# A change to a kernel

A Trainium2 kernel in Tile. Each change is traced through the code before it is run; then its result is given, and at the end why.

## The reference

~~~python
import math
import jax, jax.numpy as jnp
from jax import lax
import numpy as np
D_MODEL = 1024
BATCH = 1
SEQ = 1024
DEPTH = 2
D_BRANCH = D_MODEL
S5_GROUP = 16
S5_GROUPS = D_BRANCH // S5_GROUP
S5_STATE = 64
S5_DT_MIN = 1e-3
S5_DT_MAX = 1e-1
POOL_WINDOWS = (2, 4, 8, 16)
POOL_GROUP = D_BRANCH // len(POOL_WINDOWS)
CONV_EXPAND = 2
D_CONV = CONV_EXPAND * D_MODEL
CONV_WIDTH = 3
N_EVEN = (DEPTH + 1) // 2
N_ODD = DEPTH // 2
RMS_EPS = 1e-6
kernel_name = "hybrid_s5_pool_shortconv_trunk"
def rmsnorm(x, g):
    xf = x.astype(jnp.float32)
    return xf * lax.rsqrt(jnp.mean(xf * xf, axis=-1, keepdims=True) + RMS_EPS) * g
def _cmul(ar, ai, br, bi):
    return ar * br - ai * bi, ar * bi + ai * br
def _scan_combine(e1, e2):
    a1r, a1i, b1r, b1i = e1
    a2r, a2i, b2r, b2i = e2
    ar, ai = _cmul(a2r, a2i, a1r, a1i)
    br, bi = _cmul(a2r, a2i, b1r, b1i)
    return ar, ai, br + b2r, bi + b2i
def s5_mixer(u, a_re, a_im, log_dt, b_re, b_im, c_re, c_im, d_skip, w_glu, b_glu):
    f32 = jnp.float32
    bsz, seq, _ = u.shape
    u = u.astype(f32)
    ug = u.reshape(bsz, seq, S5_GROUPS, S5_GROUP)
    dt = jnp.exp(log_dt.astype(f32))[:, None]
    lam_re = a_re.astype(f32)
    lam_im = a_im.astype(f32)
    mag = jnp.exp(lam_re * dt)
    ang = lam_im * dt
    lb_re = mag * jnp.cos(ang)
    lb_im = mag * jnp.sin(ang)
    den = lam_re * lam_re + lam_im * lam_im
    f_re = ((lb_re - 1.0) * lam_re + lb_im * lam_im) / den
    f_im = (lb_im * lam_re - (lb_re - 1.0) * lam_im) / den
    bb_re, bb_im = _cmul(f_re[..., None], f_im[..., None],
                         b_re.astype(f32), b_im.astype(f32))
    bu_re = jnp.einsum('blgh,gph->blgp', ug, bb_re)
    bu_im = jnp.einsum('blgh,gph->blgp', ug, bb_im)
    a_r = jnp.broadcast_to(lb_re, (1, seq) + lb_re.shape)
    a_i = jnp.broadcast_to(lb_im, (1, seq) + lb_im.shape)
    _, _, s_re, s_im = lax.associative_scan(
        _scan_combine, (a_r, a_i, bu_re, bu_im), axis=1)
    y = (jnp.einsum('blgp,ghp->blgh', s_re, c_re.astype(f32))
         - jnp.einsum('blgp,ghp->blgh', s_im, c_im.astype(f32)))
    y = y.reshape(bsz, seq, D_BRANCH) + d_skip * u
    y = jax.nn.gelu(y)
    z = y @ w_glu + b_glu
    val, gate = jnp.split(z, 2, axis=-1)
    return val * jax.nn.sigmoid(gate)
def pool_mixer(u, w_pool, scale):
    bsz, seq, _ = u.shape
    uf = u.astype(jnp.float32)
    cs = jnp.cumsum(uf, axis=1)
    pos = jnp.arange(seq)
    pooled = []
    for gi, w in enumerate(POOL_WINDOWS):
        c = cs[..., gi * POOL_GROUP:(gi + 1) * POOL_GROUP]
        shifted = jnp.pad(c, ((0, 0), (w, 0), (0, 0)))[:, :seq]
        count = jnp.minimum(pos + 1, w).astype(jnp.float32)[:, None]
        pooled.append((c - shifted) / count)
    diff = jnp.concatenate(pooled, axis=-1) - uf
    diff = diff.reshape(bsz, seq, len(POOL_WINDOWS), POOL_GROUP)
    out = jnp.einsum('blgc,gcd->blgd', diff, w_pool).reshape(bsz, seq, D_BRANCH)
    return out * scale
def short_conv_mixer(h, w_in, conv_w, conv_b, w_out):
    z = h @ w_in
    x_in, b_gate, c_gate, g = jnp.split(z, 4, axis=-1)
    v = c_gate * x_in
    conv = lax.conv_general_dilated(
        v, conv_w.astype(v.dtype)[:, None, :], window_strides=(1,),
        padding=[(CONV_WIDTH - 1, 0)], dimension_numbers=('NWC', 'WIO', 'NWC'),
        feature_group_count=D_CONV) + conv_b
    y = b_gate * conv * jax.nn.silu(g)
    return y @ w_out
def setup_inputs(seed: int = 0) -> dict:
    key = jax.random.key(seed)
    ks = jax.random.split(key, 24)
    f32 = jnp.float32
    nrm = lambda k, shape, s: jax.random.normal(k, shape, f32) * s
    x = jax.random.normal(ks[0], (BATCH, SEQ, D_MODEL), f32)
    norm_g = 1.0 + nrm(ks[1], (DEPTH, D_MODEL), 0.02)
    final_g = 1.0 + nrm(ks[2], (D_MODEL,), 0.02)
    ev_w_in = nrm(ks[3], (N_EVEN, D_MODEL, 4 * D_BRANCH), D_MODEL ** -0.5)
    ev_w_out = nrm(ks[4], (N_EVEN, 2 * D_BRANCH, D_MODEL), (2 * D_BRANCH) ** -0.5)
    n_idx = jnp.arange(S5_STATE, dtype=f32)
    s5_a_re = -0.5 + nrm(ks[5], (N_EVEN, S5_GROUPS, S5_STATE), 0.01)
    s5_a_im = math.pi * n_idx + nrm(ks[6], (N_EVEN, S5_GROUPS, S5_STATE), 0.01)
    s5_log_dt = jax.random.uniform(ks[7], (N_EVEN, S5_GROUPS), f32,
                                   math.log(S5_DT_MIN), math.log(S5_DT_MAX))
    bs = (2.0 * S5_GROUP) ** -0.5
    cscale = (2.0 * S5_STATE) ** -0.5
    s5_b_re = nrm(ks[8], (N_EVEN, S5_GROUPS, S5_STATE, S5_GROUP), bs)
    s5_b_im = nrm(ks[9], (N_EVEN, S5_GROUPS, S5_STATE, S5_GROUP), bs)
    s5_c_re = nrm(ks[10], (N_EVEN, S5_GROUPS, S5_GROUP, S5_STATE), cscale)
    s5_c_im = nrm(ks[11], (N_EVEN, S5_GROUPS, S5_GROUP, S5_STATE), cscale)
    s5_d = nrm(ks[12], (N_EVEN, D_BRANCH), 1.0)
    s5_w_glu = nrm(ks[13], (N_EVEN, D_BRANCH, 2 * D_BRANCH), D_BRANCH ** -0.5)
    s5_b_glu = nrm(ks[14], (N_EVEN, 2 * D_BRANCH), 0.01)
    pool_w = nrm(ks[15], (N_EVEN, len(POOL_WINDOWS), POOL_GROUP, POOL_GROUP), POOL_GROUP ** -0.5)
    pool_scale = 1.0 + nrm(ks[16], (N_EVEN, D_BRANCH), 0.02)
    sc_w_in = nrm(ks[17], (N_ODD, D_MODEL, 4 * D_CONV), D_MODEL ** -0.5)
    sc_conv_w = nrm(ks[18], (N_ODD, CONV_WIDTH, D_CONV), CONV_WIDTH ** -0.5)
    sc_conv_b = nrm(ks[19], (N_ODD, D_CONV), 0.01)
    sc_w_out = nrm(ks[20], (N_ODD, D_CONV, D_MODEL), D_CONV ** -0.5)
    return {"x": x, "norm_g": norm_g, "final_g": final_g,
            "ev_w_in": ev_w_in, "ev_w_out": ev_w_out,
            "s5_a_re": s5_a_re, "s5_a_im": s5_a_im, "s5_log_dt": s5_log_dt,
            "s5_b_re": s5_b_re, "s5_b_im": s5_b_im, "s5_c_re": s5_c_re, "s5_c_im": s5_c_im,
            "s5_d": s5_d, "s5_w_glu": s5_w_glu, "s5_b_glu": s5_b_glu,
            "pool_w": pool_w, "pool_scale": pool_scale,
            "sc_w_in": sc_w_in, "sc_conv_w": sc_conv_w, "sc_conv_b": sc_conv_b,
            "sc_w_out": sc_w_out}
def reference(x, norm_g, final_g, ev_w_in, ev_w_out, s5_a_re, s5_a_im, s5_log_dt,
              s5_b_re, s5_b_im, s5_c_re, s5_c_im, s5_d, s5_w_glu, s5_b_glu,
              pool_w, pool_scale, sc_w_in, sc_conv_w, sc_conv_b, sc_w_out):
    out_dtype = x.dtype
    h_res = x.astype(jnp.float32)
    for layer in range(DEPTH):
        h = rmsnorm(h_res, norm_g[layer])
        if layer % 2 == 0:
            i = layer // 2
            z = h @ ev_w_in[i]
            u_a, g_a, u_b, g_b = jnp.split(z, 4, axis=-1)
            y_a = s5_mixer(u_a, s5_a_re[i], s5_a_im[i], s5_log_dt[i], s5_b_re[i], s5_b_im[i],
                           s5_c_re[i], s5_c_im[i], s5_d[i], s5_w_glu[i], s5_b_glu[i])
            y_b = pool_mixer(u_b, pool_w[i], pool_scale[i])
            y = jnp.concatenate([y_a * jax.nn.silu(g_a), y_b * jax.nn.silu(g_b)], axis=-1)
            h_res = h_res + y @ ev_w_out[i]
        else:
            i = layer // 2
            h_res = h_res + short_conv_mixer(h, sc_w_in[i], sc_conv_w[i], sc_conv_b[i], sc_w_out[i])
    return rmsnorm(h_res, final_g).astype(out_dtype)
_drawn_inputs = setup_inputs
def setup_inputs(seed=0):
    import zlib
    import numpy as np
    out = dict(_drawn_inputs(seed))
    spreads = {}
    factors = {'final_g': 21.608,
     's5_a_re': 64.0,
     's5_a_im': 41.392,
     's5_log_dt': 41.808,
     's5_b_re': 58.168,
     's5_b_im': 57.584,
     's5_c_re': 58.336,
     's5_c_im': 58.912,
     's5_b_glu': 157.475,
     'pool_scale': 53.423,
     'sc_conv_b': 25.352,
     's5_d': 2.812}
    for name, (base, spread) in spreads.items():
        noise = np.random.default_rng([zlib.crc32(name.encode()), seed]).standard_normal(out[name].shape)
        drawn = base * np.exp(spread * noise) if base else spread * noise
        out[name] = __import__('jax').numpy.asarray(drawn.astype(out[name].dtype))
    for name, factor in factors.items():
        out[name] = (out[name] * factor).astype(out[name].dtype)
    return out
~~~

## The kernel

This version passes the check below. Parts that the changes do not touch are left out, as marked.

~~~python
import math
from contextlib import ExitStack
import concourse.bass as bass
import concourse.tile as tile
from concourse import mybir
from concourse._compat import with_exitstack
F32 = mybir.dt.float32
F32R = mybir.dt.float32r
I32 = mybir.dt.int32
AF = mybir.ActivationFunctionType
ALU = mybir.AluOpType
P = 128
T = 1024
# ... lines 14 to 22 left out
def trunk(ctx: ExitStack, tc: tile.TileContext, a: dict, out: bass.AP):
# ... lines 24 to 27 left out
    wp = ctx.enter_context(tc.tile_pool(name="wp", bufs=2))
# ... lines 29 to 32 left out
    V, A, G, PE, S = nc.vector, nc.scalar, nc.gpsimd, nc.tensor, nc.sync
    LD = nc.scalar
    ctr = [0]
    def slot(tag, shape, dtype=F32):
        ctr[0] += 1
        return sp.tile(shape, dtype, tag=tag, name=f"{tag}_{ctr[0]}")
# ... lines 39 to 42 left out
    g1, g2, gf, psc, bval, bgate = (vec[:, i * 8 : i * 8 + 8] for i in range(6))
    cw = [vec[:, 48 + 16 * i : 64 + 16 * i] for i in range(3)]
    cb = vec[:, 96:112]
    def acc_tile():
        ctr[0] += 1
        return ps_acc.tile([P, T], F32, tag="acc", name=f"acc_{ctr[0]}")
# ... lines 49 to 52 left out
    def act_slot(k, shape):
        ctr[0] += 1
        return ap_.tile(shape, F32R, tag=f"a{k}", name=f"a{k}_{ctr[0]}")
# ... lines 56 to 59 left out
    def split_to(h, l, src, scale=None, e=None):
        if scale is None:
            A.activation(h, src, AF.Copy)
            (e or V).tensor_tensor(out=l, in0=src, in1=h, op=ALU.subtract)
        else:
            A.activation(h, src, AF.Copy, scale=scale)
            V.scalar_tensor_tensor(out=l, in0=src, scalar=scale, in1=h, op0=ALU.mult, op1=ALU.subtract)
# ... lines 67 to 70 left out
    def load(u):
        ctr[0] += 1
        u.raw = wp.tile([P, T], F32, tag="raw", name=f"raw_{ctr[0]}")
        LD.dma_start(u.raw[:, : u.cols], u.src)
    def wsplit(u):
        ctr[0] += 1
        u.hi = wp.tile([P, T], F32R, tag="whi", name=f"whi_{ctr[0]}")
        u.lo = wp.tile([P, T], F32R, tag="wlo", name=f"wlo_{ctr[0]}")
        c = u.cols
        split_to(u.hi[:, :c], u.lo[:, :c], u.raw[:, :c])
    def mm_k(u, acc, k, first, last, parts, wk=None):
        h, l = parts
        wk = k if wk is None else wk
        w1 = u.hi[:, wk * P : wk * P + P]
        w2 = u.lo[:, wk * P : wk * P + P]
# ... lines 86 to 104 left out
    def at(d, s, f):
        d.setdefault(s, []).append(f)
    def rms_work(sums_of, dst, n):
        nb = n // P
        def small():
            sums = sums_of()
# ... lines 111 to 133 left out
    rs = {}
# ... lines 135 to 158 left out
    LR = slot("LR", [P, 2, NG, 8])
# ... lines 160 to 177 left out
    def tt(e, o, x, y, op):
        e.tensor_tensor(out=o, in0=x, in1=y, op=op)
# ... lines 180 to 220 left out
    def s5_tables():
# ... lines 222 to 225 left out
        work = [w[:, i] for i in range(17, 21)]
# ... lines 227 to 242 left out
        A.activation(cs, ab, AF.Sin, bias=half_pi, scale=-1.0)
# ... lines 244 to 352 left out
    def s5_step(i, odd):
# ... lines 354 to 357 left out
        sh, tmp = [P, 2, 8, n], {}
# ... lines 359 to 374 left out
    def y_prep(k):
# ... lines 376 to 387 left out
        for ri in range(2):
            A.activation(Sq[64 * ri : 64 * ri + 64], s5["W"][p0, ri, g0 : g0 + 8], AF.Copy)
# ... lines 390 to 395 left out
    def y_work(k):
        def piece(q):
# ... lines 398 to 403 left out
            for i in range(4):
                g = 4 * q + i
                PE.matmul(ps[:, i * P : i * P + P], lhsT=Mi[:, 8 * (k % 2) + g], rhs=U[:, g], start=True, stop=False)
                PE.matmul(ps[:, i * P + 1 : i * P + P], lhsT=Mo[:, g], rhs=Sq[:, g, 0 : NC - 1], start=False, stop=True)
            A.activation(w, ps, AF.Square, scale=math.sqrt(0.044715))
            V.scalar_tensor_tensor(out=w, in0=w, scalar=1.0, in1=ps, op0=ALU.add, op1=ALU.mult)
            A.activation(w, w, AF.Tanh, scale=math.sqrt(2.0 / math.pi))
# ... lines 411 to 417 left out
    def evac_ua(m):
        def f(u):
            t = slot("t0", [P, T])
            tt(V, t, u.acc, rs["t"], ALU.mult)
            S.dma_start(ud[m].rearrange("p j c -> p (j c)"), t)
        return f
    def silu2(g, acc, th=None):
        th = acc if th is None else th
        tt(V, g, acc, rs["t"], ALU.mult)
        A.activation(th, g, AF.Tanh, scale=0.5)
        V.scalar_tensor_tensor(out=g, in0=th, scalar=1.0, in1=g, op0=ALU.add, op1=ALU.mult)
    def evac_ga(m):
        def f(u):
            g = slot(f"t{m % 2}", [P, T])
            silu2(g, u.acc)
            if m == 6:
                rs["sga"] = g
            else:
                S.dma_start(sgad[m], g)
# ... lines 437 to 443 left out
    def evac_ub(m):
        gi, kk = m // 2, m % 2
        def f(u):
            w = 2 << gi
            x = slot(f"t{kk}", [P, T])
            tt(V, x, u.acc, rs["t"], ALU.mult)
            cur = x
            for lv in range(gi + 1):
                o = slot(f"t{2 + lv % 2}", [P, T])
                shift_add(o, cur, 1 << lv)
                cur = o
            p = slot("t4", [P, T])
            V.scalar_tensor_tensor(out=p, in0=cur, scalar=1.0 / w, in1=x, op0=ALU.mult, op1=ALU.subtract)
            iv = invc[:, 16 * gi : 16 * gi + 16].rearrange("p (j c) -> p j c", c=2)
            pb, xb, cbk = blk(p), blk(x), blk(cur)
            tt(V, pb[:, :, 0:2], cbk[:, :, 0:2], iv, ALU.mult)
            tt(V, pb[:, :, 0:2], pb[:, :, 0:2], xb[:, :, 0:2], ALU.subtract)
            if kk == 0:
                pl["h"] = slot("td0", [P, 2, T], F32R)
                pl["l"] = slot("td1", [P, 2, T], F32R)
            split_to(pl["h"][:, kk], pl["l"][:, kk], p)
        return f
    def evac_gb(m):
        def f(u):
            g = slot(f"t{5 + m % 2}", [P, T])
            silu2(g, u.acc, slot("t7", [P, T]))
            pl["g", m % 2] = g
        return f
    def mm_pool(u, work):
        u.accs = []
        for d in range(2):
            acc = acc_tile()
# ... lines 476 to 479 left out
        def f(u):
            for d in range(2):
                m = 2 * gi + d
                y = slot("t8" if d == 0 else "t4", [P, T])
                V.scalar_tensor_tensor(out=y, in0=u.accs[d], scalar=psch[:, m : m + 1], in1=pl["g", d],
                                       op0=ALU.mult, op1=ALU.mult)
                S.dma_start(ybd[m], y)
        return f
    D_ = {}
    def fetch(name, m, tags, src):
        def f():
            t = D_[name, m] = slot(tags[m % len(tags)], [P, T])
            LD.dma_start(t, src(m))
        return f
    def evac_fb(m):
        def f(u):
            x = D_["x", m]
            tt(V, x, u.acc, x, ALU.add)
            S.dma_start(hpd[m], x)
        return f
    HB = ("LR", "C1", "B1", "B2", "C2", "t8", "K", "t7")
    H0, H1 = slice(0, 512), slice(512, T)
    PARTS = {1: ("A11", "B11"), 6: ("S2", "T2"), 7: ("S3", "T3"), 5: ("S1", "T1"),
             2: ("A12", "B21"), 4: ("A22", "T4"), 3: ("S4", "B22")}
    ORDER = (1, 6, 7, 5, 2, 4, 3)
    op_ = {}
    def op_tiles(name):
        if name in ("B11", "T2"):
            if name == "B11":
# ... lines 509 to 514 stand in the diff
            i = 2 * ("T3", "T1", "T4", "B22").index(name)
            op_[name] = (act_slot(i, [P, 4, 512]), act_slot(i + 1, [P, 4, 512]))
    def op_split(name, k, src, scale=None, e=None):
        if k == 0:
            op_tiles(name)
        h, l = op_[name]
        split_to(h[:, k], l[:, k], src, scale, e)
    wring, bring = [0], [0, [None] * 3, None]
    class Pair:
        def __init__(self, i, src, name, out, late, fetch=None):
            self.i, self.src, self.name, self.out, self.late, self.fetch = i, src, name, out, late, fetch
            self.bank, self.w, self.done = {}, {}, set()
        def load(self):
            self.raw = []
            for j in range(2):
                ctr[0] += 1
                t = slot(f"t{j}", [P, T]) if self.i % 2 else wp.tile([P, T], F32, tag="raw", name=f"raw_{ctr[0]}")
                LD.dma_start(t, self.src[j])
                self.raw.append(t)
            r0, r1 = self.raw
            self.a = {"A11": r0[:, H0], "A12": r0[:, H1], "A21": r1[:, H0], "A22": r1[:, H1]}
        def sums(self, i):
            if i not in (6, 7, 3):
                return
            a = self.a
            if i == 6:
                st = slot(f"t{2 + self.i % 2}", [P, 2, 512])
                a["S1"], a["S2"] = st[:, 0], st[:, 1]
                tt(G, a["S1"], a["A21"], a["A22"], ALU.add)
                tt(G, a["S2"], a["S1"], a["A11"], ALU.subtract)
            elif i == 7:
                a["S3"] = a["A11"]
                tt(G, a["S3"], a["A11"], a["A21"], ALU.subtract)
            else:
                a["S4"] = a["S2"]
                tt(G, a["S4"], a["A12"], a["S2"], ALU.subtract)
        def split(self, i):
            ctr[0] += 1
            t = wp.tile([P, 2, 512], F32R, tag=("whi", "wlo")[wring[0] % 2], name=f"ws_{ctr[0]}")
            wring[0] += 1
            self.w[i] = t
            split_to(t[:, 0], t[:, 1], self.a[PARTS[i][0]])
        def mm(self, i):
            r = bring[0] % 6
            if r < 3:
                bring[1][r] = acc_tile()
            j, half = bring[2][bring[0]] if bring[0] < 6 else (r % 3, r // 3)
            bank = self.bank[i] = bring[1][j][:, (H0, H1)[half]]
            bring[0] += 1
            h, l = op_[PARTS[i][1]]
            w = self.w[i]
            for k in range(4):
                w1, w2 = w[:, 0, k * P : k * P + P], w[:, 1, k * P : k * P + P]
                for j, (wt, x) in enumerate(((w1, h), (w1, l), (w2, h))):
                    PE.matmul(bank, lhsT=wt, rhs=x[:, k], start=k == 0 and j == 0, stop=k == 3 and j == 2)
        def post(self, i):
            bk = self.bank[i]
            if i == 1:
                self.o = [self.out(0), None]
                A.activation(self.o[0][:, H0], bk, AF.Copy)
            elif i == 6:
                tt(V, self.o[0][:, H1], self.o[0][:, H0], bk, ALU.add)
                if 2 in self.done:
                    self.first()
            elif i == 2:
                if 6 in self.done:
                    self.first()
            elif i == 7:
                self.o[1] = self.out(1)
                tt(V, self.o[1][:, H0], self.o[0][:, H1], bk, ALU.add)
            elif i == 5:
                tt(V, self.o[1][:, H1], self.o[1][:, H0], bk, ALU.add)
                tt(V, self.o[0][:, H1], self.o[0][:, H1], bk, ALU.add)
            elif i == 4:
                tt(V, self.o[1][:, H0], self.o[1][:, H0], bk, ALU.add)
                if self.fetch:
                    self.fetch()
            else:
                tt(V, self.o[0][:, H1], self.o[0][:, H1], bk, ALU.add)
            self.done.add(i)
# ... lines 595 to 613 stand in the diff
            if t + 2 < n:
                seq[t + 2][0].split(seq[t + 2][1])
            if t + 4 < n:
                seq[t + 4][0].sums(seq[t + 4][1])
            if t:
                q, j = seq[t - 1]
                later += q.post(j)
            for f in tail.get(t - n + 7, []):
                f()
            for f in later[:2]:
                f()
# ... lines 625 to 632 stand in the diff
        return lambda: seq[-1][0].post(seq[-1][1])
# ... lines 634 to 641 stand in the diff
            t = slot(HB[m] if j else ("t9", "t6")[m % 2], [P, T])
            if j:
                D_["ya", m] = t
            return t
        def fetch():
            D_["sga", m] = slot(f"t{4 + m % 2}", [P, T])
            LD.dma_start(D_["sga", m], sgad[m])
        def late(o):
            s, y = D_["sga", m], o[1]
            return [
                lambda: A.activation(o[0], o[0], AF.Tanh, bias=bgh[:, m : m + 1], scale=0.5),
                lambda: V.scalar_tensor_tensor(out=s, in0=o[0], scalar=1.0, in1=s, op0=ALU.add, op1=ALU.mult),
                lambda: V.scalar_tensor_tensor(out=y, in0=y, scalar=bval[:, m : m + 1], in1=s,
                                               op0=ALU.add, op1=ALU.mult),
            ]
        return Pair(m, (glu[8 + m], glu[m]), ("glu", m), out, late, fetch)
    ss2 = {}
    def evac_fa(m):
        def f(u):
            x = D_["hp", m]
            h = D_["h", m] = slot(HB[m], [P, T])
            tt(V, h, u.acc, x, ALU.add)
            S.dma_start(hrd[m], h)
            if m == 0:
                ss2["a"] = slot("t6", [P, T])
                A.activation(ss2["a"], h, AF.Square)
            else:
                q = slot(f"t{4 + m % 2}", [P, T])
                A.activation(q, h, AF.Square)
                tt(G, ss2["a"], ss2["a"], q, ALU.add)
        return f
    def fa_half(m, hs):
        u, x = units[idx["fa", m]], D_["hp", m]
        if hs is H0:
            D_["h", m] = slot(HB[m], [P, T])
            if m == 6:
                ss2["q"] = slot("t9", [P, 2, 512])
        h, q = D_["h", m], ss2["q"][:, m % 2]
        tt(V, h[:, hs], u.acc[:, hs], x[:, hs], ALU.add)
        A.activation(q, h[:, hs], AF.Square)
        if hs is H1:
            S.dma_start(hrd[m], h)
    def ss_half(m, hs):
        tt(V, ss2["a"][:, hs], ss2["a"][:, hs], ss2["q"][:, m % 2], ALU.add)
    def mm_halves(hs):
        def f(u, work):
            places = spread(work, 15)
            us = [units[idx["fa", m]] for m in (6, 7)]
            for i, u in enumerate(us):
                if hs is H0:
                    u.acc = acc_tile()
                for k in range(NK):
                    if i or k:
                        for g in next(places):
                            g()
                    h, l = act[k]
                    w1, w2 = u.hi[:, k * P : k * P + P], u.lo[:, k * P : k * P + P]
                    for j, (w, x) in enumerate(((w1, h), (w1, l), (w2, h))):
                        PE.matmul(u.acc[:, hs], lhsT=w, rhs=x[:, hs], start=k == 0 and j == 0, stop=k == NK - 1 and j == 2)
        return f
    H_ = {}
    def x_pair(i):
        def late(v):
            H_["t"] = [None, None]
            c = H_["c"]
            def start(j):
                t = H_["t"][j] = slot(HB[2 + j], [P, T])
                n = 2 * i + j
                A.activation(t, v[j], AF.Identity, bias=cb[:, n : n + 1], scale=cw[2][:, n : n + 1])
            def tap(j, s):
                n = 2 * i + j
                t, w = H_["t"][j], cw[2 - s][:, n : n + 1]
                tb, vb = blk(t), blk(v[j])
                V.scalar_tensor_tensor(out=t[:, s * P :], in0=v[j][:, : T - s * P], scalar=w, in1=t[:, s * P :],
                                       op0=ALU.mult, op1=ALU.add)
                V.scalar_tensor_tensor(out=tb[:, 0:s, 1:], in0=vb[:, 8 - s :, 0 : P - 1], scalar=w, in1=tb[:, 0:s, 1:],
                                       op0=ALU.mult, op1=ALU.add)
            return [lambda: tt(G, v[1], v[1], c[1], ALU.mult), lambda: tt(V, v[0], v[0], c[0], ALU.mult),
                    lambda: start(0), lambda: tap(0, 1), lambda: tap(0, 2),
                    lambda: start(1), lambda: tap(1, 1), lambda: tap(1, 2)]
        return late
    def g_pair(i):
        def late(g):
            def one(j):
                th = slot(f"t{4 + j}", [P, T])
                A.activation(th, g[j], AF.Tanh, scale=0.5)
                V.scalar_tensor_tensor(out=g[j], in0=th, scalar=1.0, in1=g[j], op0=ALU.add, op1=ALU.mult)
                tt(G, H_["t"][j], H_["t"][j], g[j], ALU.mult)
            return [lambda: one(0), lambda: None, lambda: one(1)]
        return late
    def b_pair(i):
        def late(b):
            def one(j):
                tt(V, b[j], b[j], H_["t"][j], ALU.mult)
                S.dma_start(y2d[2 * i + j], b[j])
            return [lambda: one(0), lambda: one(1)]
        return late
    SC = (("c", 32, lambda i: lambda o: [], ("t9", HB[0])), ("x", 0, x_pair, ("t6", HB[1])),
          ("g", 48, g_pair, (HB[4], HB[5])), ("b", 16, b_pair, (HB[6], HB[7])))
    def sc_pair(i, j):
        key, base, kind, tags = SC[j]
        def out(r):
            if r == 0:
                H_[key] = [None, None]
            t = H_[key][r] = slot(tags[r], [P, T])
            return t
        return Pair(4 * i + j, (scin[base + 2 * i], scin[base + 2 * i + 1]), (key, i), out, kind(i))
    J_ = {"T": {}, "o": {}, "w": {}, "raw": {}, "h": {}, "bank": {}, "ring": 0, "acc": [None] * 3}
    JT = (1, 5, 7, 6, 4, 2, 3)
    JO = {0: (HB[0], HB[1]), 1: (HB[4], HB[5]), 2: (HB[2], HB[3]), 3: (HB[6], HB[7])}
    def y2_load(o, n0, n, hs):
        S.dma_start(o, y2d[n0 : n0 + n, :, hs].rearrange("n p t -> p n t"))
    def x_load(k, hs):
        if "x" not in J_:
            J_["x"] = slot("big", [P, 8, T])
        y2_load(J_["x"][:, 2 * k : 2 * k + 2, hs], 2 * k, 2, hs)
    def b21_load(k):
        y2_load(J_["x"][:, 2 * k : 2 * k + 2, H1], 8 + 2 * k, 2, H0)
# ... lines 760 to 777 left out
        A.activation(t, t, AF.Copy, scale=-1.0)
    def plus(t, src):
        G.dma_start(t, src, accum_op=ALU.add)
# ... lines 781 to 801 left out
            t = wp.tile([P, T], F32, tag="raw", name=f"raw_{ctr[0]}")
# ... lines 803 to 817 left out
            h = wp.tile([P, T], F32R, tag="whi", name=f"whi_{ctr[0]}")
            l = wp.tile([P, T], F32R, tag="wlo", name=f"wlo_{ctr[0]}")
# ... lines 820 to 827 left out
    def j_mm(t, mid):
# ... lines 829 to 832 left out
        bank = J_["bank", t] = J_["acc"][r % 3][:, (H0, H1)[r // 3]][:, : c.stop - c.start]
        J_["ring"] += 1
        wh, wl = J_["w", min(t, 24 + t % 4)]
        for n in range(8):
# ... lines 837 to 839 left out
            w1, w2 = wh[:, n * P : n * P + P], wl[:, n * P : n * P + P]
# ... lines 841 to 867 left out
        A.activation(o, o, AF.Copy, scale=gf[:, 2 * p + 1 : 2 * p + 2])
# ... lines 869 to 878 left out
    def j_rms(c, last):
        def sums():
            if "rs" not in J_:
                J_["rs"] = slot("rs", [P, T])
            return [J_["ss"][:, c]] + ([J_["sq"]] if last else [])
# ... lines 884 to 893 left out
    win, wout, glu, scin, scout, pw = a["win"], a["wout"], a["glu"], a["scin"], a["scout"], a["pw"]
# ... lines 895 to 911 left out
    for m in range(8):
        add(("fb", m), Unit(wout[8 + m], mm_full, evac_fb(m),
                            fetch=fetch("x", m, ("t9", "rs", "t0"), lambda m: a["xT"][m])))
    glu_pairs = [glu_pair(m) for m in range(8)]
    for m in range(8):
        half = {6: H0, 7: H1}.get(m)
        add(("fa", m), Unit(wout[m], mm_halves(half) if half else mm_full, None if half else evac_fa(m),
                            fetch=fetch("hp", m, ("t2", "t3"), lambda m: hpd[m]) if m < 7 else None))
    sc_pairs = [sc_pair(i, j) for i in range(8) for j in range(4)]
    s5["U"] = {}
    odd_work, even_work = [], []
    def w_alloc():
        s5["W"] = slot("big", [P, 2, 32, NC])
        odd_work.extend(s5_step(i, True) for i in range(4))
        even_work.extend(s5_step(i, False) for i in range(4))
    def at_mid(s, work):
        mids.setdefault(s, []).extend(work)
# ... lines 929 to 932 left out
    for k in range(8):
# ... lines 934 to 937 left out
        if k % 2 == 0:
            o = [lambda k=k, i=i: odd_work[k // 2 - 1][i]() for i in range(4)] if k else [lambda: None] * 4
            at_mid(s, [t[0], x[0], t[1], x[1], *n, o[0], t[2], *b])
        else:
            at_mid(s, [t[0], o[1], x[0], t[1], o[2], x[1], *n, t[2], o[3], *b])
    at_mid(9, x_work(7))
    at_mid(10, [lambda i=i: odd_work[3][i]() for i in range(4)])
    for i, m in enumerate((("gb", 6), ("gb", 7), ("ga", 2), ("ga", 3))):
        at_mid(idx[m], [lambda i=i, j=j: even_work[i][j]() for j in range(4)])
# ... lines 947 to 949 left out
    def c2_load():
        s5["C2"] = slot("C2", [P, NG, NH])
        S.dma_start(s5["C2"], a["cswap"])
        ts(G, s5["C2"], s5["C2"], -1.0, ALU.mult)
    ysteps = [idx["ga", 3] + i for i in range(4)] + [idx["fb", 1] + i for i in range(4)]
    at(pre, 11, c2_load)
    for k in range(8):
# ... lines 957 to 959 left out
        at_mid(ysteps[k], y_work(k))
        if k != 3:
            at(pre, ysteps[k] + 1, lambda k=k: y_store(k))
    def yb_load(k):
        h, l = act_tiles(k)
        D_["yb", k] = l.bitcast(F32)
        S.dma_start(D_["yb", k], ybd[k])
    def yb_split(k):
        split_to(*act[k], D_["yb", k])
    def y_load(ks):
        for k in ks:
            D_["y", k] = slot(HB[k], [P, T])
            S.dma_start(D_["y", k], yd[k].rearrange("p j c -> p (j c)"))
    def tmps():
        D_["tmp"] = [slot(f"t{4 + i}", [P, 2, 512]) for i in range(2)]
    def tmp(k):
        return D_["tmp"][k // 2][:, k % 2]
    def y_ops(k):
        y0, y1 = D_["y", k], D_["y", k + 4]
        return [
            lambda: (op_split("B11", k, y0[:, H0], 0.5), tt(G, tmp(k), y1[:, H1], y0[:, H1], ALU.subtract)),
            lambda: (op_split("B21", k, y1[:, H0], 0.5), tt(V, y0[:, H0], y0[:, H0], tmp(k), ALU.add)),
            lambda: (op_split("T2", k, y0[:, H0], 0.5), tt(G, y0[:, H1], y1[:, H1], y0[:, H0], ALU.subtract)),
            lambda: tt(G, y1[:, H0], y1[:, H0], y0[:, H0], ALU.subtract),
        ]
    def next_ya(ks):
        for k in ks:
            h, l = act_tiles(k)
            split_to(h, l, D_["ya", k], 0.25)
    g7 = idx["fb", 0] - 1
    at_mid(g7, [lambda k=k: (yb_load(k), yb_split(k - 3) if k > 2 else None) for k in range(7)])
    at(post, g7, lambda: (yb_load(7), mi_load(2), S.dma_start(sgad[6], rs["sga"]), y_store(3), [yb_split(k) for k in range(4, 8)]))
# ... lines 992 to 994 left out
    at(pre, f7 - 2, tmps)
    for k in range(4):
        at_mid(f7 - 2 + k // 2, [lambda k=k, i=i: y_ops(k)[i]() for i in range(4)])
    at(pre, f7, lambda: (glu_pairs[0].load(), glu_pairs[1].load()))
    at(post, f7, lambda: begin_pairs(glu_pairs, "glu"))
    glu_work = {0: [lambda: units[f7].evac(units[f7])]}
    for k in range(4):
        at(glu_work, k // 2, lambda k=k: op_split("T3", k, tmp(k), 0.5))
        at(glu_work, 2 + k // 2, lambda k=k: op_split("T1", k, D_["y", k][:, H1], 0.5))
        at(glu_work, 4 + k // 2, lambda k=k: op_split("T4", k, D_["y", k + 4][:, H0], 0.5))
        at(glu_work, 7 + k // 2, lambda k=k: op_split("B22", k, D_["y", k + 4][:, H1], 0.5))
    fa0 = idx["fa", 0]
    def first_of(s):
        load(units[s])
        load(units[s + 1])
    glu_tail = {1: [lambda: first_of(fa0)], 4: [lambda: next_ya((0, 1))], 5: [lambda: wsplit(units[fa0]), lambda: next_ya((2, 3))]}
    f6, f7a = idx["fa", 6], idx["fa", 7]
    def h_part(k, hs, gain=True, e=V):
        h, r = D_["h", k][:, hs], rs["t"][:, hs]
        if gain:
# ... lines 1015 to 1024 stand in the diff
                h_part(k, H0)
# ... lines 1026 to 1077 stand in the diff
               4: [lambda: [jb_split(1, n) for n in range(4)], lambda: jw_load(5)],
               5: [lambda: jw_split(0), lambda: [jb_split(1, n) for n in range(4, 8)], lambda: jw_load(3),
                   lambda: jw_load(6), lambda: jw_load(7), lambda: jw_sum(4)]}
    j_pre, j_mid = {}, {}
    NS = 32
    for w in range(1, 28):
        at(j_pre, {26: 18, 27: 20}.get(w, w - 1), lambda w=w: jw_split(w))
    for x in range(6):
        i = JT[x + 1]
        for n in range(8):
            if x == 0:
                at(j_pre, n // 2, lambda i=i, n=n: jb_sum(i, n, V))
            at(j_pre, 4 * x + n // 2, lambda i=i, n=n: jb_split(i, n))
    for x in (1, 2):
        for n in range(8):
            at(j_pre, 4 * x + n // 2 - 1, lambda i=JT[x + 1], n=n: jb_sum(i, n, V))
    for k in range(4):
# ... lines 1095 to 1098 left out
    for p in range(4):
# ... lines 1100 to 1109 left out
        at(j_pre, 22 + p, lambda p=p: j_sq(p, H0))
    rH, rQ = j_rms(H0, False), [j_rms(at_q(q), True) for q in range(2)]
    j_mid[26] = {4: [rH[0]]}
    j_mid[27] = {7: [rH[1]]}
    for m in range(8):
        at(j_pre, 28 + m // 2, lambda m=m: j_norm(m, H0, G if m % 2 else V))
# ... lines 1116 to 1120 left out
    def norm_q(q):
        c = at_q(q)
        j_norm(6, c, V, True)
        for m, e in ((7, G), (0, V), (1, V), (2, G), (3, V), (4, V), (5, G)):
            j_norm(m, c, e)
    at(j_pre, 31, lambda: norm_q(0))
    xs = slot("big", [P, NK, T])
    for i in range(3):
        ctr[0] += 1
        u = units[i]
        if i < 2:
            u.raw = wp.tile([P, T], F32, tag="raw", name=f"raw_{ctr[0]}")
            u.hi = wp.tile([P, T], F32R, tag="whi", name=f"whi_{ctr[0]}")
            u.lo = wp.tile([P, T], F32R, tag="wlo", name=f"wlo_{ctr[0]}")
        else:
            u.raw, u.hi, u.lo = slot("t0", [P, T]), slot("t1", [P, T], F32R), slot("td1", [P, T], F32R)
    def x_in(k, n0=0, n1=T):
        S.dma_start(xs[:, k, n0:n1], a["xT"][k, :, n0:n1])
    def w_in(i, c0, c1):
        S.dma_start(units[i].raw[:, c0:c1], win[i, :, c0:c1])
    def x_split(k, n0=0, n1=T):
        h, l = act_tiles(k) if n0 == 0 else act[k]
        g = g1[:, k : k + 1]
        A.activation(h[:, n0:n1], xs[:, k, n0:n1], AF.Copy, scale=g)
        V.scalar_tensor_tensor(out=l[:, n0:n1], in0=xs[:, k, n0:n1], scalar=g, in1=h[:, n0:n1],
                               op0=ALU.mult, op1=ALU.subtract)
    def w_split(i, c0, c1):
        u = units[i]
        split_to(u.hi[:, c0:c1], u.lo[:, c0:c1], u.raw[:, c0:c1])
    ssq = slot("t8", [P, T])
    def sq_x(k):
        if k == 0:
            A.activation(ssq, xs[:, k], AF.Square)
        else:
            q = slot(f"t{6 + k % 2}", [P, T])
            A.activation(q, xs[:, k], AF.Square)
            tt(V, ssq, ssq, q, ALU.add)
    warm = cp.tile([P, 1], F32, name="warm")
    A.activation(warm, ones[:, 0:1], AF.Tanh)
    wps = aux_tile()
    for i in range(14):
        PE.matmul(wps[:, 0:P], lhsT=ones, rhs=ones, start=True, stop=True)
# ... lines 1163 to 1193 left out
    for i in range(3, 5):
        load(units[i])
    ts(V, psch, psc, 0.5, ALU.mult)
    ts(V, bgh, bgate, 0.5, ALU.mult)
    for i in range(3):
        units[i].acc = acc_tile()
    rs["t"] = slot("rs", [P, T])
    s5_tables()
    rw = rms_work(lambda: [ssq], lambda: rs["t"], T)
    order = [(k, i) for k in range(6) for i in range(3)] + [(k, i) for i in range(3) for k in (6, 7)]
    for k, i in order:
        if (k, i) == (6, 0):
            rw[0]()
        elif (k, i) == (6, 1):
            wsplit(units[3])
        elif (k, i) == (7, 1):
            rw[1]()
            A.activation(warm, ones[:, 0:1], AF.Tanh)
        mm_k(units[i], units[i].acc, k, k == 0, k == NK - 1, act[k])
    def steps(s0, s1, first, early=False):
        for s in range(s0, s1):
            u = units[s]
            if s == s0 and early:
                first()
            if s + 1 < s1:
                wsplit(units[s + 1])
            if s + 2 < s1:
                load(units[s + 2])
            if u.fetch:
                u.fetch()
            if s == s0:
                if not early:
                    first()
            elif units[s - 1].evac:
                units[s - 1].evac(units[s - 1])
            for f in pre.get(s, []):
                f()
            u.mm(u, mids.get(s, []))
            for f in post.get(s, []):
# ... lines 1233 to 1239 stand in the diff
        for k in range(5, 8):
            for f in late[:3] if k == 7 else []:
# ... lines 1242 to 1248 stand in the diff
            j_post(t - 1)
        else:
            late = end2()
        for f in j_pre.get(t, []):
            f()
        if t in (1, 2):
            late[t - 1]()
        j_mm(t, j_mid.get(t, {}))
    j_post(NS - 1)
    for f in j_pre[NS] + rQ[1]:
        f()
    norm_q(1)
def kernel(**inputs):
    import numpy as np
    import concourse.bacc as bacc
    from concourse.bass_utils import run_bass_kernel_spmd
    x = {k: np.asarray(v) for k, v in inputs.items()}
# ... lines 1266 to 1294 left out
    arrays = {
# ... lines 1296 to 1306 left out
        "glu": units_of(x["s5_w_glu"][0]),
# ... lines 1308 to 1313 left out
    aps = {k: nc.dram_tensor(f"in_{k}", v.shape, mybir.dt.from_np(v.dtype), kind="ExternalInput").ap()
           for k, v in arrays.items()}
    out = nc.dram_tensor("out_t", (NK, P, T), F32, kind="ExternalOutput").ap()
# ... lines 1317 to 1321 left out
~~~

## The check

Each version is built for the chip and then run in the instruction-level simulator with its race detector on. The run must end, and the outputs must be finite and agree with the reference within bounds. A version can fail by a data race, a semaphore race, a deadlock, NaN or inf, wrong values, a read of memory that it has not written, or a refusal by the build. The simulator fills memory that was never written with NaN and refuses most reads of bytes that still belong to an earlier tile. Tile gives a tile its slot at its first write; tiles of one tag take their slots in the order in which the code first writes them, while other ready work may be reordered; a deadlock over slots is found when the kernel is built.

## Change 1, to the kernel above

~~~diff
--- before.py
+++ after.py
@@ -509,6 +509,8 @@
                 op_["big"] = slot("big", [P, 4, 4, 512], F32R)
             i = 0 if name == "B11" else 2
             op_[name] = (op_["big"][:, i], op_["big"][:, i + 1])
+        elif name == "B12":
+            op_[name] = (op_["big"][:, 2], op_["big"][:, 3])
         elif name == "B21":
             op_[name] = tuple(slot(f"td{i}", [P, 4, 512], F32R) for i in range(2))
         else:
@@ -595,19 +597,21 @@
             return self.late(self.o) if i == 3 else []
         def first(self):
             tt(V, self.o[0][:, H0], self.o[0][:, H0], self.bank[2], ALU.add)
-    START = {"glu": (1, 6, 2, 7, 5, 4, 3), "sc": (1, 2, 6, 7, 5, 4, 3)}
-    BANKS = {"glu": ((0, 0), (1, 0), (2, 0), (0, 1), (1, 1), (2, 1)), "sc": ((0, 0), (1, 0), (2, 0), (2, 1), (0, 1), (1, 1))}
+    START = {"glu": (1, 6, 2, 7, 5, 4, 3)}
+    BANKS = {"glu": ((0, 0), (1, 0), (2, 0), (0, 1), (1, 1), (2, 1)), "sc": ((0, 0), (1, 0), (2, 0), (0, 1), (1, 1), (2, 1))}
     def sequence(pairs, kind):
+        if kind == "sc":
+            return [(p, i) for p in pairs for i in ORDER]
         st = [(pairs[j], i) for i in START[kind][:5] for j in range(2)]
         st += [(pairs[j], i) for j, i in ((0, 4), (0, 3), (1, 4), (1, 3))]
         return st + [(p, i) for p in pairs[2:] for i in ORDER]
-    def run_pairs(pairs, kind, work, pework, tail):
+    def run_pairs(pairs, kind, work, tail, later=()):
         seq = sequence(pairs, kind)
         bring[2] = BANKS[kind]
         n = len(seq)
-        later = []
+        later = list(later)
         bring[0] = 0
-        loads = {seq.index((p, 3)) - 1: pairs[p.i + 2] for p in pairs[:-2]}
+        loads = {seq.index((p, 3)) - 1: q for p, q in zip(pairs, pairs[2:])}
         for t, (p, i) in enumerate(seq):
             for f in work.get(t, []):
                 f()
@@ -625,8 +629,6 @@
             later = later[2:]
             if t in loads:
                 loads[t].load()
-            for f in pework.get(t, []):
-                f()
             p.mm(i)
         for f in later:
             f()
@@ -634,8 +636,9 @@
     def begin_pairs(pairs, kind):
         seq = sequence(pairs, kind)
         for p, i in seq[:2]:
+            p.sums(i)
             p.split(i)
-        for p, i in seq[:4]:
+        for p, i in seq[2:4]:
             p.sums(i)
     def glu_pair(m):
         def out(j):
@@ -1015,10 +1018,6 @@
             V.scalar_tensor_tensor(out=h, in0=h, scalar=g2[:, k : k + 1], in1=r, op0=ALU.mult, op1=ALU.mult)
         else:
             tt(e, h, h, r, ALU.mult)
-    def h_gain():
-        for k in range(6):
-            h = D_["h", k][:, H1]
-            A.activation(h, h, AF.Copy, scale=g2[:, k : k + 1])
     def h_b11():
         for k in range(5):
             if k < 4:
@@ -1026,52 +1025,92 @@
             if k:
                 op_split("B11", k - 1, D_["h", k - 1][:, H0])
     def h_b21(k):
-        op_split("B21", k, D_["h", k + 4][:, H0], e=V if k % 2 else G)
-    def h_diff(k):
-        x, y = D_["h", k + 4][:, H1], D_["h", k][:, H1]
-        if k < 2:
-            tt(G, tmp(k), x, y, ALU.subtract)
-        else:
-            V.scalar_tensor_tensor(out=tmp(k), in0=x, scalar=g2[:, k + 4 : k + 5], in1=y, op0=ALU.mult, op1=ALU.subtract)
-    def h_t2():
-        for k in range(4):
-            tt(G if k % 2 else V, tmp(k), tmp(k), rs["t"][:, H1], ALU.mult)
-        b = [D_["h", k][:, H0] for k in range(4)]
-        for k in range(5):
-            if k < 4:
-                tt(V, b[k], b[k], tmp(k), ALU.add)
-            if k:
-                op_split("T2", k - 1, b[k - 1])
+        h_part(k + 4, H0)
+        op_split("B21", k, D_["h", k + 4][:, H0])
+    def h_b12(k):
+        h_part(k, H1)
+        op_split("B12", k, D_["h", k][:, H1])
+    def h_b22(k):
+        h_part(k + 4, H1)
+        op_split("B22", k, D_["h", k + 4][:, H1])
+        tt(G, tmp(k), D_["h", k + 4][:, H1], D_["h", k][:, H1], ALU.subtract)
     def h_t1(k):
-        h_part(k + 4, H1, k > 1, G)
-        tt(G, D_["h", k][:, H1], D_["h", k + 4][:, H1], D_["h", k][:, H0], ALU.subtract)
+        h = D_["h", k]
+        tt(V, h[:, H1], h[:, H1], h[:, H0], ALU.subtract)
+        op_split("T1", k, h[:, H1])
+        tt(V, h[:, H0], D_["h", k + 4][:, H1], h[:, H1], ALU.subtract)
+        tt(G, D_["h", k + 4][:, H0], D_["h", k + 4][:, H0], h[:, H0], ALU.subtract)
+    def h_t2(k):
+        op_split("T2", k, D_["h", k][:, H0])
     def h_t4(k):
-        tt(G, D_["h", k + 4][:, H0], D_["h", k + 4][:, H0], D_["h", k][:, H0], ALU.subtract)
+        op_split("T4", k, D_["h", k + 4][:, H0])
     def rs_new():
         rs["t"] = slot("rs", [P, T])
     rms2 = [rms_work(lambda hs=hs: [ss2["a"][:, hs]], lambda hs=hs: rs["t"][:, hs], 512) for hs in (H0, H1)]
     def placed(n, d):
         return [lambda i=i: [f() for f in d.get(i, [])] for i in range(n)]
     at(pre, f6, fetch("hp", 7, ("t2", "t3"), lambda m: hpd[m]))
-    at_mid(f6, placed(15, {3: [lambda: (sc_pairs[0].load(), sc_pairs[1].load())], 6: [h_gain],
-                           9: [lambda: fa_half(6, H0), lambda: ss_half(6, H0)]}))
+    at_mid(f6, placed(15, {3: [lambda: (sc_pairs[0].load(), sc_pairs[1].load())], 9: [lambda: fa_half(6, H0), lambda: ss_half(6, H0)]}))
     at(pre, f7a, lambda: (rs_new(), fa_half(7, H0), ss_half(7, H0)))
-    at_mid(f7a, placed(15, {3: [rms2[0][0], tmps, lambda: h_diff(0), lambda: h_diff(1)],
+    at_mid(f7a, placed(15, {3: [rms2[0][0]],
                             7: [rms2[0][1]], 8: [lambda: fa_half(6, H1), h_b11],
-                            9: [lambda: ss_half(6, H1), lambda: begin_pairs(sc_pairs, "sc")]}))
-    sc_work = {0: [lambda: fa_half(7, H1), lambda: h_part(4, H0), lambda: ss_half(7, H1), lambda: h_part(5, H0)],
-               1: [lambda: h_b21(0), lambda: h_part(6, H0), lambda: h_b21(1), lambda: h_part(7, H0),
-                   lambda: h_diff(2), lambda: h_b21(2), lambda: h_b21(3)],
-               3: [lambda: h_diff(3)],
-               4: [h_t2]}
-    for k in range(4):
-        at(sc_work, 5, lambda k=k: op_split("T3", k, tmp(k)))
-        at(sc_work, 6, lambda k=k: h_t1(k))
-        at(sc_work, 7, lambda k=k: op_split("T1", k, D_["h", k][:, H1]))
-        at(sc_work, 7, lambda k=k: h_t4(k))
-        at(sc_work, 8, lambda k=k: op_split("T4", k, D_["h", k + 4][:, H0]))
-        at(sc_work, 9, lambda k=k: op_split("B22", k, D_["h", k + 4][:, H1]))
-    sc_pe = {1: [rms2[1][0]], 3: [rms2[1][1]]}
+                            9: [lambda: ss_half(6, H1), lambda: (first_w(0, 0), first_w(1, 0))]}))
+    fw, fo, facc = {}, {}, {}
+    def first_w(u, kh):
+        ctr[0] += 1
+        if u < 2:
+            t = fw[u, kh] = wp.tile([P, 2, 512], F32R, tag=("whi", "wlo")[u], name=f"ws_{ctr[0]}")
+        else:
+            if u == 2:
+                fw["x", kh] = act_slot(kh, [P, 2, 2, 512])
+            t = fw[u, kh] = fw["x", kh][:, u - 2]
+        split_to(t[:, 0], t[:, 1], sc_pairs[u // 2].raw[u % 2][:, (H0, H1)[kh]])
+    def first_mm(n):
+        q, u = n // 4, n % 4
+        half, kh = q // 2, q % 2
+        if kh == 0 and u % 2 == 0:
+            facc[half, u // 2] = acc_tile()
+        bank = facc[half, u // 2][:, (H0, H1)[u % 2]]
+        h, l = op_[("B11", "B21", "B12", "B22")[q]]
+        w = fw[u, kh]
+        for k in range(4):
+            w1, w2 = w[:, 0, k * P : k * P + P], w[:, 1, k * P : k * P + P]
+            for j, (wt, x) in enumerate(((w1, h), (w1, l), (w2, h))):
+                PE.matmul(bank, lhsT=wt, rhs=x[:, k], start=kh == 0 and k == 0 and j == 0, stop=kh == 1 and k == 3 and j == 2)
+    def first_out(half, u):
+        if half == 0:
+            t = fo[u] = slot(("t9", "t3", "t6", HB[1])[u], [P, T])
+            H_.setdefault("cx"[u // 2], [None, None])[u % 2] = t
+        hs = (H0, H1)[half]
+        A.activation(fo[u][:, hs], facc[half, u // 2][:, (H0, H1)[u % 2]], AF.Copy)
+    first_pre = {0: [lambda: fa_half(7, H1), lambda: first_w(2, 0), lambda: ss_half(7, H1)],
+                 1: [lambda: first_w(3, 0), lambda: h_b21(0)],
+                 2: [lambda: first_w(0, 1), lambda: h_b21(1)],
+                 3: [lambda: first_w(1, 1), lambda: h_b21(2)],
+                 4: [lambda: h_b21(3), lambda: first_w(2, 1)],
+                 5: [lambda: first_w(3, 1), lambda: first_out(0, 0), lambda: h_b12(0)],
+                 6: [lambda: first_out(0, 1), lambda: h_b12(1), lambda: h_b12(2), tmps],
+                 7: [lambda: first_out(0, 2), lambda: h_b12(3)],
+                 8: [lambda: h_b22(0), lambda: h_b22(1)],
+                 9: [lambda: h_b22(2), lambda: h_b22(3)],
+                 10: [lambda: h_t1(0)],
+                 11: [lambda: h_t1(1)],
+                 12: [lambda: h_t2(0), lambda: h_t2(1), lambda: first_out(0, 3), lambda: h_t1(2)],
+                 13: [lambda: first_out(1, 0), lambda: h_t1(3)],
+                 14: [lambda: first_out(1, 1), lambda: h_t2(2), lambda: h_t2(3), lambda: h_t4(0)],
+                 15: [lambda: first_out(1, 2), lambda: h_t4(1), lambda: h_t4(2), lambda: h_t4(3)]}
+    first_pe = {2: [rms2[1][0]], 4: [rms2[1][1]]}
+    at(first_pre, 4, lambda: sc_pairs[2].load())
+    at(first_pre, 6, lambda: sc_pairs[3].load())
+    at(first_pre, 14, lambda: begin_pairs(sc_pairs[2:], "sc"))
+    sc_work = {0: [lambda: first_out(1, 3), lambda: [op_split("T3", k, tmp(k)) for k in range(4)]]}
+    def first_pairs():
+        for n in range(16):
+            for f in first_pre.get(n, []):
+                f()
+            for f in first_pe.get(n, []):
+                f()
+            first_mm(n)
     sc_tail = {-2: [lambda: jw_load(0), lambda: jw_load(1)],
                2: [lambda: [x_load(k, H0) for k in range(4)], lambda: jw_load(4)],
                3: [lambda: jw_load(2), lambda: [x_load(k, H1) for k in range(4)]],
@@ -1233,7 +1272,7 @@
                 f()
     N = len(units)
     steps(3, fa0, lambda: [units[i].evac(units[i]) for i in range(3)], True)
-    end = run_pairs(glu_pairs, "glu", glu_work, {}, glu_tail)
+    end = run_pairs(glu_pairs, "glu", glu_work, glu_tail)
     next_ya((4,))
     def first_fa():
         late = end()
@@ -1242,7 +1281,8 @@
                 f()
             next_ya((k,))
     steps(fa0, N, first_fa, True)
-    end2 = run_pairs(sc_pairs, "sc", sc_work, sc_pe, sc_tail)
+    first_pairs()
+    end2 = run_pairs(sc_pairs[2:], "sc", sc_work, sc_tail, sc_pairs[1].late(fo))
     late = []
     for t in range(NS):
         if t:
~~~

### Trace

1. Hunks in order.
   - `op_tiles`: "B12" takes `op_["big"]` rows 2, 3.
   - `sequence`/`BANKS`/`run_pairs`: "sc" uses plain `ORDER`, the bank map changes, `pework` goes, a `later` argument arrives, `loads` is zipped.
   - `begin_pairs`: `sums` runs before `split` for the first two.
   - `h_*` helpers: `h_gain`, `h_diff` and the old `h_t2` go; `h_b12`, `h_b22` and new `h_t1`, `h_t2`, `h_t4` arrive (HB tiles, tmp t4/t5, a2..a7).
   - `first_w`, `first_mm`, `first_out`: pairs 0 and 1 become 16 plain products (tags whi, wlo, a0, a1, acc, t9, t3, t6, C1).
   - `first_pre`, `first_pe`, `first_pairs`, `sc_work`: the schedule.
   - Calls: `run_pairs(sc_pairs[2:], "sc", sc_work, sc_tail, sc_pairs[1].late(fo))`.

2. "B12" in `big` rows 2, 3. B12 is read at n = 8..11 (`q = n // 4` = 2). T2 reuses those rows of the same tile, first written by `h_t2(0)` in `first_pre[12]`, after `first_mm(11)` in code order. Tile orders the write behind the reads. Closed.

3. Algebra of the 16 products. n=0: q=0, half 0, kh 0, B11, u=0. n=4: B21, kh 1, same bank, `start` false. n=9: q=2, half 1, kh 0, B12, u=1. n=15: B22, kh 1, u=3, `stop` at k=3, j=2. Weight `raw[u % 2][:, (H0, H1)[kh]]` matches `A11 = r0[:, H0]`, `A12 = r0[:, H1]`. The four sums are the classical block product.

4. PSUM. An acc tile is [P, 1024] fp32, 4 KiB, so each half is one 2 KiB bank. Each bank therefore holds one open group. The Trainium skill's PSUM page says a `first_mm` clears only its own bank and quadrants, so the groups left open across n=0..7 do not erase one another. The code keeps three acc tiles in its ring: fa6, fa7, facc[0,0], facc[0,1], facc[1,0], facc[1,1] rotate. The sixth needs facc[0,0], emptied at pre 5 and 6, before n=10. Later ring tiles need facc[0,1] (emptied by pre 12), facc[1,0] (pre 14) and facc[1,1] (`sc_work[0]`, ahead of mm at t=2). No cycle. The pool's exact buffer count is left out.

5. Weight slots. whi and wlo have two buffers each. `first_w(0, 0)` runs at place 9 of fa7; fa6's halves end before place 7, so its slot frees. fw[0,1] takes fa7's slot. At pre 14 `begin_pairs` splits p2's products 1 and 6 into the slots of fw[0,0] and fw[1,0], last read at n=8 and n=9 (56 glu splits leave `wring` even). Then t=0 and t=1 take fw[0,1] and fw[1,1], last read at n=12 and 13. Closed.

6. Act slots. fw["x",0] is a0 and fw["x",1] is a1, 8 KiB each, as is [P, 4, 512]. T3 takes a0, a1 in `sc_work[0]`, after n=15. T1 takes a2, a3 at pre 10, B22 a6, a7 at pre 8, T4 a4, a5 at pre 14. The fa matmuls reading `act[k]` precede all of these. No tag waits on a later instruction.

7. Raw loads. Pair 2 loads at pre 4; pair 0's raws are last read by `first_w(0, 1)` and `first_w(1, 1)` at pre 2 and 3. Pair 3 loads t0, t1 at pre 6; pair 1's raws are last read at pre 4 and 5. `loads` for pair 2 is t=5; its last raw reads are at t=2 and t=3. Closed.

8. Transforms. `rms2[1][1]` runs in `first_pe[4]`, and `h_b12(0)` at pre 5, so rs H1 is written in time. With `h_gain` gone, `h_part(k, H1)` applies g2 once for all eight k. `h_t1`: T1 = B12 - B11, h[H0] = B22 - T1 = T2, h[k+4][H0] = B21 - T2 = T4, the old sign. tmp = B22 - B12 = T3. All splits of the overwritten halves come earlier. Closed.

9. Output tags. t9: `ss2["q"]` is last read at pre 0, fo[0] first written at pre 5. t3: hp 7 is last read at pre 0, fo[1] at pre 6. t6: the sums tile feeds `rms2[1][0]` at n=2, fo[2] at pre 7. C1: D_["h", 1] is last read by `h_t2(1)`, listed just before `first_out(0, 3)`. Pair 3's `st` also uses t3, at t=4 (`seq[8]`); the deferred list of eight items is drained two per trip, t=0..3, so fo[1] is finished. Closed.

10. Does the deferred work get the right tiles? The call is `sc_pairs[1].late(fo)`. `sc_pairs[1]` has kind `x_pair(0)`, whose `late(v)` expects `self.o`, a two-entry list of the x outputs. `fo` is a dict with keys 0..3, filled by `t = fo[u] = slot(("t9", "t3", "t6", HB[1])[u], [P, T])`. u = 0, 1 read `sc_pairs[u // 2]` = pair 0, key "c" with base 32, the c_gate. u = 2, 3 are pair 1, key "x". So v[0] is fo[0], the c tile, and v[1] is fo[1].

11. Follow it. `c = H_["c"]`, and `H_.setdefault("cx"[u // 2], [None, None])[u % 2] = t` makes that list [fo[0], fo[1]]. The deferred items `tt(G, v[1], v[1], c[1], ALU.mult)` and `tt(V, v[0], v[0], c[0], ALU.mult)` then multiply c by itself. `start(j)` and `tap(j, s)` convolve v[0], v[1], so they see c². fo[2] and fo[3] are written by `first_out` and read by no printed line; `H_["x"]` is likewise unread there. Does any printed line rekey fo to 0, 1 for x? None does. The reference wants `v = c_gate * x_in`. The in-place operand is legal and ordered, so no race or NaN arises.

12. Size of the error. Conv channels 0..255 of 2048 hold conv(c²). With roughly unit-variance c and x, c² - c·x has rms about 2 in an eighth of the channels. After gating, the shift in the mixer's output is a few tenths. The residual from layer 0 is roughly 20 (pool_scale about 53 dominates; S5 dt underflows to nearly nothing), so the final output moves by about 2 percent. The inputs scale `sc_conv_b` by 25, to about 0.25, a smaller effect than this one, and the kernel carries hi/lo split products for accuracy. The bound itself is not printed, but a shift of this size should exceed it.

13. Remaining places. `begin_pairs` reordering: for glu, `sums(1)` returns at once; for sc, S2 is formed before `split(6)`, and S3 overwrites A11 only after `split(1)` and S2. With `ORDER`, post(6) sees no 2 in `done`, and post(2) calls `first()`. The bank map equals the plain ring. Pair 2's outputs in HB[4], HB[5] come after T4's and T1's reads. x_pair's HB[2], HB[3] start at t=1, after `h_t2(2)`, `h_t2(3)` at pre 14.

14. Weighing. Slots, banks and order close in the printed lines. The one fault is certain on every schedule: `late(fo)` hands c where x belongs. The forecast is finite, wrong values, with the unprinted tolerance the only doubt.

Verdict before the run: it gives wrong values (chance of passing: 5 in 100).

### Result

The version gave wrong values.

~~~text
output 0 (1, 1024, 1024): relative error 2.220e-02 (under 2e-2 is asked for); farthest at (0, 0, 314): -30.90609359741211 for -18.53700065612793
~~~

## Trying a fix

Steps 10 to 12 found it: relative error 2.220e-02 against 2e-2 matches the predicted 2 percent from `sc_pairs[1].late(fo)`. The deferred list needs the x tiles at positions 0 and 1, namely fo[2] and fo[3]; fo keeps its four keys for `first_out`.

~~~diff
--- before.py
+++ after.py
@@ -1283,5 +1283,5 @@
     steps(fa0, N, first_fa, True)
     first_pairs()
-    end2 = run_pairs(sc_pairs[2:], "sc", sc_work, sc_tail, sc_pairs[1].late(fo))
+    end2 = run_pairs(sc_pairs[2:], "sc", sc_work, sc_tail, sc_pairs[1].late([fo[2], fo[3]]))
     late = []
     for t in range(NS):
~~~

By the call, `first_out(0, 2)` and `first_out(0, 3)` have made both x tiles, and `sc_work[0]` fills the last half before the first deferred product. The taps then see c times x. The x tiles in t6 and C1 now live until t=3, but their next outputs belong to pairs far later. The remaining risk is a second numerical fault hidden below 2.220e-02 or one in left-out lines. Chance of passing: 93 in 100.

The patched version passed the check.

The run confirms that the two x tiles were what `late` lacked; it was made in the simulator, and the patched version was not run on a chip. The patch cures the fault and gives up no part of the change. The forecast's "in t6 and C1 now live until t=3" is false for t6: `tap(0, 2)`, item five, reads it last at t=2. No second place to mend shows in the printed lines.

## Why change 1 failed

The deciding rule is in the kernel's code: `late` takes its own pair's two outputs by positions 0 and 1. Before the change `Pair.post` kept it by calling `self.late(self.o)`, where `self.o` holds only that pair's tiles. Tile orders accesses to the tiles that it is given and cannot tell that another tile was meant. A chip executing these instructions would compute the same wrong product (not run).

The trace in hindsight. The forecast was right. Steps 10 and 11 decided it, by following `fo` into `late(v)` and `H_["c"]`. Step 13 is false in one detail: "HB[2], HB[3] start at t=1". Eight deferred items drained two per trip put `start(0)` in trip 1 but `start(1)`, item six, in trip 2; the ordering conclusion stands. Step 12's "about 2 percent" came out close, but its activation sizes were estimates and its tolerance a guess; the error passed the bound by only about 11 percent of it. Step 4's acc pool count and step 6's `act[k]` tags rest on left-out lines. The patched version shares every slot, bank and schedule line, which settles those doubts for the simulator only.

To carry over. When a special path computes outputs for several pairs and calls an existing handler directly, check that the container's keys match the positions the handler indexes, and that every computed output has a reader.
